# A change to a kernel

A Trainium2 kernel in Tile. Each change is traced through the code before it is run; then its result is given, and at the end why.

## The inputs

From the reference program:

~~~python
D_MODEL = 1024
BATCH = 1
SEQ = 512
DEPTH = 1
DILATED_GROUPS = ((128, 1), (512, 4), (2048, 16))
N_ATT_GROUPS = 3
ATT_HEADS_PER_GROUP = 4
ATT_HEAD_DIM = 128
ATT_WIDTH = N_ATT_GROUPS * ATT_HEADS_PER_GROUP * ATT_HEAD_DIM
ATT_OUT_WIDTH = ATT_HEADS_PER_GROUP * ATT_HEAD_DIM
ATT_Q_BLOCK = 128
ROPE_THETA = 500000.0
ROPE_DIMS = ATT_HEAD_DIM // 4
MLSTM_HEADS = 4
MLSTM_WIDTH = D_MODEL
MLSTM_HEAD_DIM = MLSTM_WIDTH // MLSTM_HEADS
MLSTM_CHUNK = 64
CONV_WIDTH = 4
D_FF = ((8 * D_MODEL // 3 + 127) // 128) * 128
RMS_EPS = 1e-6
COL_SIZES = (ATT_WIDTH, ATT_WIDTH, ATT_WIDTH, 2 * MLSTM_WIDTH, MLSTM_WIDTH, MLSTM_WIDTH,
             MLSTM_HEADS, MLSTM_HEADS, D_MODEL, D_MODEL)
IN_WIDTH = 3 * ATT_WIDTH + 4 * MLSTM_WIDTH + 2 * MLSTM_HEADS + 2 * D_MODEL
DEPTH_2 = 2
N_MIXERS = 2
N_HEADS = 16
HEAD_DIM = 64
N_KV_HEADS = 4
GROUP = N_HEADS // N_KV_HEADS
IDX_HEADS = 8
IDX_DIM = 64
TOPK_MAX = 256
Q_BLOCK = 128
ROPE_THETA_2 = 10000.0
CONV_WIDTH_2 = 3
def setup_inputs(seed=0):
    out = dict(first_inputs(seed))
    for name, value in second_inputs(seed + 1).items():
        if name != "x":
            out[name + "_2"] = value
    return out
def setup_inputs(seed=0):
    import zlib
    import numpy as np
    out = dict(_drawn_inputs(seed))
    spreads = {}
    factors = {'conv_b': 8.0,
     'mlstm_i_bias': 64.0,
     'ffn2_post_g': 3.201,
     'norm1_g_2': 6.359,
     'norm2_g_2': 8.0,
     'attn_q_norm_g_2': 8.0,
     'attn_k_norm_g_2': 8.0,
     'idx_k_ln_g_2': 8.0,
     'idx_k_ln_b_2': 8.0}
    for name, (base, spread) in spreads.items():
        noise = np.random.default_rng([zlib.crc32(name.encode()), seed]).standard_normal(out[name].shape)
        drawn = base * np.exp(spread * noise) if base else spread * noise
        out[name] = __import__('jax').numpy.asarray(drawn.astype(out[name].dtype))
    for name, factor in factors.items():
        out[name] = (out[name] * factor).astype(out[name].dtype)
    return out
~~~

## The kernel

This version passes the check below. Parts that the changes do not touch are left out, as marked.

~~~python
import math
from contextlib import ExitStack
import numpy as np
import concourse.bass as bass
import concourse.tile as tile
from concourse import mybir
from concourse._compat import with_exitstack
F32 = mybir.dt.float32
F32R = mybir.dt.float32r
BF = mybir.dt.bfloat16
I32 = mybir.dt.int32
AF = mybir.ActivationFunctionType
ALU = mybir.AluOpType
AX = mybir.AxisListType
P = 128
S = 512
D = 1024
ND = D // P
NT = S // P
DFF = 2816
EPS = 1e-6
NEG = -1e30
STAGES = ("ffn1", "mix", "ffn2", "dsa", "ffn3", "conv", "ffn4")
MIX_COLS = {}
# ... lines 25 to 29 left out
DSA_COLS = {"q": 0, "k": 1024, "v": 1280, "qi": 1536, "ki": 2048, "wi": 2112}
C_ID, C_INV, C_PERM, C_ZSEL, C_EXP, C_MASK, C_ROPC, C_ROPS, C_END = (
    0, 128, 130, 258, 458, 714, 1866, 2378, 2890)
C_KEEP = C_PERM
# ... lines 34 to 60 left out
class Weights:
    NRAW, NHL = 3, 4
    def __init__(self, nc, raw_pool, hl_pool, aside_pools, plan):
        self.nc, self.rp, self.hp, self.ap = nc, raw_pool, hl_pool, aside_pools
        self.units = []
        self.chunks = []
        for key, src, kt, cols, subs, aside in plan:
            self.chunks.append((src, kt, cols, len(self.units) + len(subs)))
            for s in subs:
                self.units.append((key, len(self.chunks) - 1, s, aside))
        self.raw = {}
        self.parts = {}
        self.n_load = self.n_split = self.n_take = self.n_done = self.n_ring = 0
        self.pool_lo = False
    def _load(self):
        src, kt, cols, _ = self.chunks[self.n_load]
        t = self.rp.tile([P, kt, cols], F32, tag="raw", name=f"raw{self.n_load}")
        self.nc.sync.dma_start(t, src)
        self.raw[self.n_load] = t
        self.n_load += 1
    def _loads(self):
        whole = 0
        if self.n_split < len(self.units):
            whole = self.units[self.n_split][1]
        else:
            whole = len(self.chunks)
        while self.n_load < min(len(self.chunks), whole + self.NRAW):
            self._load()
    def pump(self, most=None):
        nc = self.nc
        todo = len(self.units) if most is None else most
        while self.n_split < min(len(self.units), self.n_done + 2 * self.NHL) and todo:
# ... lines 93 to 100 left out
            hi, lo = (p.tile(shape, F32R, tag=t, name=f"{t}{self.n_split}") for p, t in pools)
# ... lines 102 to 108 left out
    def take(self, key):
        if self.n_split <= self.n_take:
            self.pump()
        assert self.units[self.n_take][0] == key, (self.units[self.n_take][0], key)
        got = self.parts.pop(self.n_take)
        self.n_take += 1
        return got
    def done(self):
        self.n_ring -= not self.units[self.n_done][3]
        self.n_done += 1
        self.pump()
def chunk_T(key, w, k0, kt, c0, cols, aside=False):
    src = w[k0 * P:(k0 + kt) * P, c0:c0 + cols].rearrange("(k p) c -> p k c", p=P)
    subs = [(0, kt, c, min(c + P, cols)) for c in range(0, cols, P)]
    return (key, src, kt, cols, subs, aside)
def chunk_N(key, w, k0, kt, c0, cols):
    src = w[k0 * P:(k0 + kt) * P, c0:c0 + cols].rearrange("(k p) c -> p k c", p=P)
    subs = [(k, k + 2, 0, cols) for k in range(0, kt, 2)]
    return (key, src, kt, cols, subs, False)
HALVES = ((0, 12), (12, 10))
def plan_out(key, w):
    plan = [chunk_T(key, w, 0, ND, c, 256) for c in range(0, D - 256, 256)]
    plan.append(chunk_T(key, w, 0, ND, D - 256, P))
    return plan + [chunk_T(key, w, k, ND // 2, D - P, P, True) for k in (0, ND // 2)]
def plan_ffn(n, wg, wu, wd, aside=True):
    plan = []
    for t0, nt in HALVES:
# ... lines 136 to 146 left out
def plan_mix(A):
    w = A["w_in"][0]
    C = MIX_COLS
# ... lines 150 to 156 left out
    def qk(n):
        return [chunk_T("mix", w, 0, ND, C["qk"] + o + 256 * n, 256) for o in (0, 1024)]
# ... lines 159 to 171 left out
def plan_dsa(A):
    w = A["attn_w_in_2"][0]
    C = DSA_COLS
    plan = [chunk_T("dsa", w, 0, ND, C["ki"], 72)]
    plan += [chunk_T("dsa", w, 0, ND, C["qi"] + 256 * c, 256) for c in range(2)]
    plan.append(chunk_T("dsa", w, 0, ND, C["k"], 256))
    plan += [chunk_T("dsa", w, 0, ND, C["q"] + 256 * c, 256) for c in range(4)]
    plan.append(chunk_T("dsa", w, 0, ND, C["v"], 256))
    return plan + plan_out("dsa", A["attn_w_out_2"][0])
def plan_conv(A):
    w = A["conv_w_in_2"][0]
    plan = []
    for d in range(0, ND, 2):
        for n in (1, 2, 0):
            plan.append(chunk_T("conv", w, 0, ND, D * n + P * d, 256))
    return plan + plan_out("conv", A["conv_w_out_2"][0])
@with_exitstack
def body(ctx: ExitStack, tc: tile.TileContext, A: dict, consts: bass.AP, out: bass.AP,
# ... lines 190 to 193 left out
    cp = ctx.enter_context(tc.tile_pool(name="cst", bufs=1))
    bp = ctx.enter_context(tc.tile_pool(name="big", bufs=1))
    rawp = ctx.enter_context(tc.tile_pool(name="raw", bufs=Weights.NRAW))
    hlp = ctx.enter_context(tc.tile_pool(name="hl", bufs=Weights.NHL))
    tp = ctx.enter_context(tc.tile_pool(name="tmp", bufs=4))
    sp = ctx.enter_context(tc.tile_pool(name="side", bufs=2))
    sp1 = ctx.enter_context(tc.tile_pool(name="side1", bufs=2))
    cl = ctx.enter_context(tc.tile_pool(name="col", bufs=8))
    pmm = ctx.enter_context(tc.tile_pool(name="pmm", bufs=4, space=bass.MemoryType.PSUM))
    pbg = ctx.enter_context(tc.tile_pool(name="pbg", bufs=1, space=bass.MemoryType.PSUM))
    uniq = [0]
    def nm(s):
        uniq[0] += 1
        return f"{s}_{uniq[0]}"
    def big(tag, dt=F32, shape=(P, S)):
        return bp.tile(list(shape), dt, tag=tag, name=nm(tag))
    def tmp(shape=(P, S), dt=F32):
        return tp.tile(list(shape), dt, tag="t", name=nm("t"))
    def side(tag, shape, dt=F32):
        return sp.tile(list(shape), dt, tag=tag, name=nm(tag))
    def colt(shape=(P, 4)):
        return cl.tile(list(shape), F32, tag="col", name=nm("col"))
    def pm():
        return pmm.tile([P, S], F32, tag="mm", name=nm("mm"))
    def pb(tag):
        return pbg.tile([P, 1024], F32, tag=tag, name=nm(tag))
# ... lines 220 to 225 left out
        elif st in ("ffn3", "ffn4"):
# ... lines 227 to 234 left out
    W = Weights(nc, rawp, hlp, (((sp, "ada_w"), (sp, "ada_w")), ((sp1, "wide"), (sp1, "wide"))), plan)
    xn = {}
    for j in range(NT):
        for h in range(2):
            xn[j, h] = big(f"U{2 * j + h}")
            nc.sync.dma_start(xn[j, h], A["x"][0, P * j:P * (j + 1), S * h:S * (h + 1)])
    cst = cp.tile([P, C_KEEP], F32, tag="cst", name="cst")
    nc.scalar.dma_start(cst, consts[:, 0:C_KEEP])
    ident = cst[:, C_ID:C_ID + P]
    masks = cp.tile([P, 1152], BF, tag="masks", name="masks")
    nc.gpsimd.dma_start(masks, consts[:, C_MASK:C_MASK + 1152])
    dram = ctx.enter_context(tc.tile_pool(name="dram", bufs=1, space=bass.MemoryType.DRAM))
    inv_col, sgn_col = cst[:, C_INV:C_INV + 1], cst[:, C_INV + 1:C_INV + 2]
    W.pump()
    ones = cp.tile([P, P], F32, tag="ones", name="ones")
    nc.vector.memset(ones, 1.0)
    mhalf = cp.tile([P, 4], F32, tag="mhalf", name="mhalf")
    nc.vector.memset(mhalf, -0.5)
# ... lines 253 to 255 left out
    for n in ("ffn1_pre_g", "ffn1_post_g", "mix_pre_g", "mix_post_g", "ffn2_pre_g", "ffn2_post_g",
              "mlstm_head_g", "conv_b", "norm1_g_2", "norm2_g_2", "conv_w_2"):
        a = A[n]
        if n == "conv_w_2":
            a = a[0]
        r = a.shape[0] * a.shape[1] // P
        nc.scalar.dma_start(rowsA[at:at + r, :], a.rearrange("l (r p) -> (l r) p", p=P))
        colA[n] = at
# ... lines 264 to 268 left out
    nc.scalar.dma_start(rowsB[64:72, :], A["c_2"].rearrange("l (r p) -> (l r) p", p=P))
    for i, n in enumerate(("attn_q_norm_g_2", "attn_k_norm_g_2", "idx_k_ln_g_2", "idx_k_ln_b_2")):
        for h in range(2):
            nc.scalar.dma_start(rowsB[72 + i:73 + i, 64 * h:64 * h + 64], A[n])
    gb = cp.tile([P, 1], F32, tag="gb", name="gb")
    nc.vector.memset(gb, 0.0)
    nc.scalar.dma_start(gb[0:4, :], A["mlstm_i_bias"].rearrange("o h -> h o"))
    nc.scalar.dma_start(gb[32:36, :], A["mlstm_f_bias"].rearrange("o h -> h o"))
    cA = cp.tile([P, P], F32, tag="cA", name="cA")
    cB = cp.tile([P, P], F32, tag="cB", name="cB")
    for rows, cols in ((rowsA, cA), (rowsB, cB)):
        ps = pm()
        nc.tensor.transpose(ps[:, :P], rows, ident)
        nc.vector.tensor_copy(cols, ps[:, :P])
    def gcol(n, d, n_cols=1):
        c = colA[n] + d
        return cA[:, c:c + n_cols]
    half_post = {}
    for n in ("ffn1_post_g", "ffn2_post_g"):
        half_post[n] = cp.tile([P, ND], F32, tag="h" + n, name="h" + n)
        nc.vector.tensor_scalar(half_post[n], gcol(n, 0, ND), 0.5, None, op0=ALU.mult)
    X = [big(f"X{d}") for d in range(ND)]
    table = [None]
    def act(o, i, f, **kw):
        want = "nle" if f in (AF.Exp, AF.Ln) else "silu" if f == AF.Silu else "sig" if f == AF.Sigmoid else "sin" if f == AF.Sin else None
        if want is not None and want != table[0]:
            if want == "nle":
                nc.scalar.preload_act_table_set("natural_log_exp_and_others")
            table[0] = want
        nc.scalar.activation(o, i, f, **kw)
    csilu = cp.tile([P, ND], F32, tag="csilu", name="csilu")
    act(csilu, cB[:, 64:72], AF.Silu)
    class Sums:
        def __init__(self):
            self.acc = self.r = None
            self.n = [0, 0]
            self.rest = {}
            self.work = {}
        def square(self, t, h=None):
            c = cols_of(h)
            if self.n[h or 0] == 0:
                self.acc = self.acc or side("acc", (P, S))
                sq = self.acc
            else:
                sq = side("sq", (P, S))
            nc.scalar.activation(sq[:, c], t[:, c], AF.Square)
            for i in (0, 1) if h is None else (h,):
                self.n[i] += 1
            return sq
        def add(self, t, final, eng=None, h=None, sq=None):
            c = cols_of(h)
            sq = sq or self.square(t, h)
            if final:
                self.rest[h] = sq
            elif sq is not self.acc:
                (eng or nc.vector).tensor_tensor(self.acc[:, c], self.acc[:, c], sq[:, c], op=ALU.add)
        def gather(self, h=None):
            ps = pb("B" if h else "A")
            blocks = range(NT) if h is None else range(2 * h, 2 * h + 2)
            rest = {j: self.rest.get(j // 2, self.rest.get(None)) for j in blocks}
            todo = [(j, self.acc, rest[j] is None) for j in blocks]
            todo += [(j, rest[j], True) for j in blocks if rest[j] is not None]
            for i, (j, t, stop) in enumerate(todo):
                nc.tensor.matmul(ps[:, P * j:P * (j + 1)], t[:, P * j:P * (j + 1)], ones, start=i == 0,
                                 stop=stop, skip_group_check=True)
            v, y = colt(), colt()
            c = slice(blocks[0], blocks[-1] + 1)
            nc.vector.tensor_scalar(v[:, c], ps[:, P * blocks[0]:P * blocks[-1] + 1:P], 1.0 / D, EPS,
                                    op0=ALU.mult, op1=ALU.add)
            nc.gpsimd.tensor_tensor(y[:, c], v[:, c], mhalf[:, c], op=ALU.pow)
            self.work[h] = ps, blocks, c, v, y
        def root(self, h=None):
            _, _, c, v, y = self.work[h]
            z = colt()
            self.r = self.r or colt()
            nc.vector.tensor_tensor(z[:, c], y[:, c], y[:, c], op=ALU.mult)
            nc.vector.scalar_tensor_tensor(z[:, c], v[:, c], -0.5, z[:, c], op0=ALU.mult, op1=ALU.mult)
            nc.vector.scalar_tensor_tensor(self.r[:, c], z[:, c], 1.5, y[:, c], op0=ALU.add, op1=ALU.mult)
        def spread(self, h=None):
            ps, blocks = self.work[h][:2]
            for j in blocks:
                nc.tensor.matmul(ps[:, S + P * j:S + P * (j + 1)], self.r[:, j:j + 1].to_broadcast([P, P]),
                                 ident, start=True, stop=True)
            return ps[:, S:2 * S]
    def cols_of(h):
        return slice(0, S) if h is None else slice(256 * h, 256 * h + 256)
    def mm3(ps, whi, wlo, hhi, hlo, start, stop):
        nc.tensor.matmul(ps, whi, hhi, start=start, stop=False)
        nc.tensor.matmul(ps, whi, hlo, start=False, stop=False)
        nc.tensor.matmul(ps, wlo, hhi, start=False, stop=stop)
    side_work = []
    slow_work = []
    deferred = []
    def step():
        todo, deferred[:] = deferred[:], []
        for f in todo:
            f()
        if side_work:
            try:
                next(side_work[0])
            except StopIteration:
                side_work.pop(0)
    def slow_step():
        if slow_work:
            try:
                next(slow_work[0])
            except StopIteration:
                slow_work.pop(0)
    def finish_side():
        while side_work or deferred:
            step()
    def one_T(key, rhs, m=P):
        hi, lo = W.take(key)
        ps = pm()
        n = len(rhs)
        for k in range(n):
            mm3(ps[:m], hi[:, k, :], lo[:, k, :], rhs[k][0], rhs[k][1], k == 0, k == n - 1)
        return ps
    beside = []
    def proj_T(key, n, rhs, evac, group=0, m=P, late=None, got=None, end=None):
        K = len(rhs)
        if group:
            parts = [W.take(key) for _ in range(group)]
            pss = [pm() for _ in range(group)]
            def products(c, ks, h):
                (hi, lo), ps, t = parts[c], pss[c], cols_of(h)
                for k in ks:
                    mm3(ps[:hi.shape[2], t], hi[:, k, :], lo[:, k, :], rhs[k][0][:, t], rhs[k][1][:, t],
                        k == 0, k == K - 1)
# ... lines 398 to 412 left out
            for c, ps in enumerate(pss):
                products(c, range(cut, K), 1)
                if late and c == 0:
                    late.root()
                    W.done()
                    continue
                step()
                if late and c == 1:
                    got(late.spread())
                    evac(0, pss[0])
                evac(c, ps)
                while late and len(deferred) > 1:
                    deferred.pop(0)()
                W.done()
        for c in range(group, n):
            if end and c == n - 1:
                two = [W.take(key), W.take(key)]
                def products(ps, ks, h):
                    t = cols_of(h)
                    for k in ks:
                        (hi, lo), kk = two[k // (K // 2)], k % (K // 2)
                        mm3(ps[:, t], hi[:, kk, :], lo[:, kk, :], rhs[k][0][:, t], rhs[k][1][:, t], k == 0, k == K - 1)
                last_in_halves(products, K, lambda ps, h: evac(c, ps, h), end)
                W.done()
                W.done()
# ... lines 438 to 442 left out
            slow_step()
    def last_in_halves(products, K, evac, sums):
        p0, p1 = pm(), pm()
        products(p0, range(K), 0)
        evac(p0, 0)
        products(p1, range(K // 2), 1)
        sums().gather(0)
        products(p1, range(K // 2, K), 1)
        sums().root(0)
        evac(p1, 1)
    def in_halves(sums, make, between=None):
        todo = between or [lambda: sums.gather(1), lambda: sums.root(1)]
        Rs = big("R")
        for _ in half_maker(sums, make, 0, Rs):
            if todo:
                todo.pop(0)()
        beside.append(lambda: [None for _ in half_maker(sums, make, 1, Rs)])
    def half_maker(sums, make, h, Rs):
        R = sums.spread(h)
        t = cols_of(h)
        nc.scalar.copy(Rs[:, t], R[:, t])
        made = [make(d, h, R, Rs) for d in range(ND)]
        next(made[0])
        for d in range(ND):
            if d + 1 < ND:
                next(made[d + 1])
            next(made[d])
            if d:
                next(made[d - 1], None)
            if d == ND - 1:
                next(made[d], None)
            yield
    def proj_N(key, kt, lhs, evac, mids=()):
        pss = [pm() for _ in range(NT)]
        for k0 in range(0, kt, 2):
            hi, lo = W.take(key)
# ... lines 479 to 481 left out
            for k, j in order:
                ahi, alo = lhs(k, j)
                s, e = k == 0, k == kt - 1
                nc.tensor.matmul(pss[j], ahi, hi[:, k - k0, :], start=s, stop=False)
                nc.tensor.matmul(pss[j], ahi, lo[:, k - k0, :], start=False, stop=False)
                nc.tensor.matmul(pss[j], alo, hi[:, k - k0, :], start=False, stop=e)
                if e and j < len(mids) and mids[j]:
                    mids[j]()
            step()
# ... lines 491 to 495 left out
    def split(hi, lo, src):
        nc.scalar.copy(hi, src)
        nc.vector.tensor_tensor(lo, src, hi.bitcast(F32), op=ALU.subtract)
    def h_tiles():
        return [(big(f"H{d}", F32R), big(f"L{d}", F32R)) for d in range(ND)]
    xs = [None]
    def x_square(d, h=None):
        if d == 0 and not h:
            xs[0] = Sums()
        return xs[0].square(X[d], h)
    def x_done(d, h=None, soon=True, sq=None):
        sq = sq or x_square(d, h)
        xs[0].add(X[d], d == ND - 1 and (soon or h == 1), nc.gpsimd if d < 5 or h is not None else nc.vector, h, sq)
    def gain_only(n):
        H = h_tiles()
        def make(d, h=None):
            hi, lo = H[d]
            g, t = gcol(n, d), cols_of(h)
            nc.scalar.activation(hi[:, t], X[d][:, t], AF.Copy, scale=g)
            return lambda: nc.vector.scalar_tensor_tensor(lo[:, t], X[d][:, t], g, hi.bitcast(F32)[:, t],
                                                          op0=ALU.mult, op1=ALU.subtract)
        return H, make
    def to_sbuf(ps, tag):
        t = big(tag)
        nc.scalar.copy(t, ps)
        return t
    left_over = []
    def times_norm(out, a, d, t, R, Rs):
        if d % 2:
            nc.gpsimd.tensor_tensor(out, a, Rs[:, t], op=ALU.mult)
        else:
            nc.vector.tensor_tensor(out, a, R[:, t], op=ALU.mult)
    def normed(gains, shift):
        H = h_tiles()
        def make(d, h, R, Rs):
            t = cols_of(h)
            hi, lo = H[d]
            xr = tmp()[:, t]
            times_norm(xr, X[d][:, t], d, t, R, Rs)
            yield
            nc.vector.tensor_scalar(xr, xr, gains(d), shift(d), op0=ALU.mult, op1=ALU.add)
            nc.scalar.copy(hi[:, t], xr)
            yield
            nc.vector.tensor_tensor(lo[:, t], xr, hi.bitcast(F32)[:, t], op=ALU.subtract)
        in_halves(xs[0], make, left_over)
        return H
    def ffn(key, H, late, down, end, closing=None):
        R = None
        def got(ps):
            nonlocal R
            R = to_sbuf(ps, "R")
        for half, (t0, nt) in enumerate(HALVES):
            acts = [(big(f"U{2 * i}", F32R), big(f"U{2 * i + 1}", F32R)) for i in range(nt)]
            sil = {}
            def evac(c, ps):
                q, up, i = c // 4, (c % 4) // 2, c % 2
                if not up:
                    s = tmp()
                    if late is not None:
                        nc.vector.tensor_tensor(s, ps, R, op=ALU.mult)
                        act(s, s, AF.Silu)
                    else:
                        act(s, ps, AF.Silu)
                    sil[2 * q + i] = s
                else:
                    s = sil.pop(2 * q + i)
                    nc.vector.tensor_tensor(s, s, ps, op=ALU.mult)
                    if late is not None:
                        nc.gpsimd.tensor_tensor(s, s, R, op=ALU.mult)
                    split(*acts[2 * q + i], s)
            proj_T(key, 2 * nt, H, evac, group=0 if half else 4, late=None if half else late, got=got)
            kh = nt // 2
            def products(ps, parts, ks, h=None):
                t = cols_of(h)
                for k in ks:
                    (hi, lo), kk = parts[k // kh], k % kh
                    mm3(ps[:, t], hi[:, kk, :], lo[:, kk, :], acts[k][0][:, t], acts[k][1][:, t], k == 0, k == nt - 1)
            for dp in range(0, ND - 2, 2):
                pss = [pm(), pm()]
                for part in range(2):
                    for i in range(2):
                        got = {part: W.take(key)}
                        if part and leaving:
                            give(leaving.pop(0))
                        products(pss[i], got, range(part * kh, part * kh + kh))
# ... lines 581 to 584 left out
            for d in (ND - 2, ND - 1):
                if half and end and d == ND - 1:
                    for _ in closing or ():
                        pass
                    got = [W.take(key), W.take(key)]
                    last_in_halves(lambda ps, ks, h: products(ps, got, ks, h), nt,
                                   lambda ps, h: down(half, d, ps, h), end)
                    W.done()
                    W.done()
                    break
                ps = pm()
                for part in range(2):
                    got = {part: W.take(key)}
                    if part and leaving:
                        give(leaving.pop(0))
                    products(ps, got, range(part * kh, part * kh + kh))
# ... lines 601 to 603 left out
                    slow_step()
                    if half and closing:
                        next(closing, None)
    def post_norm(F, sums, gains, more=None):
        def make(d, h, R, Rs):
            t = cols_of(h)
            times_norm(F[d][:, t], F[d][:, t], d, t, R, Rs)
            yield
            nc.vector.scalar_tensor_tensor(X[d][:, t], F[d][:, t], gains(d), X[d][:, t], op0=ALU.mult, op1=ALU.add)
            lo = more(d, h) if more else None
            square = x_square(d, h)
            yield
            if lo:
                lo()
            x_done(d, h, not more, square)
        if more:
            in_halves(sums, make)
            return
        Rs = big("U23")
        first = half_maker(sums, make, 0, Rs)
        next(first)
        sums.gather(1)
        next(first)
        sums.root(1)
        for _ in first:
            pass
        second = half_maker(sums, make, 1, Rs)
        next(second)
        next(second)
        xs[0].gather(0)
        next(second)
        xs[0].root(0)
        next(second)
        def go_on():
            next(second)
        left_over.extend([go_on] * 3 + [lambda: (next(second), next(second, None), xs[0].gather(1)),
                                        lambda: None, lambda: xs[0].root(1)])
    def ffn_block1(n, H, following):
        F = [None] * ND
        sums = Sums()
        def down(half, d, ps, h=None):
            t = cols_of(h)
            if half == 0:
                F[d] = big(f"F{d}")
                nc.scalar.copy(F[d], ps)
            else:
                nc.vector.tensor_tensor(F[d][:, t], F[d][:, t], ps[:, t], op=ALU.add)
                sums.add(F[d], d == ND - 1, nc.gpsimd if d < 5 else nc.vector, h)
        def closing():
            while slow_work:
                slow_step()
                yield
            if not following and "dsa" in stages:
                yield from modulation_end()
        ffn(n, H, xs[0], down, lambda: sums, closing())
        H, make = gain_only(following) if following else (None, None)
        hp = half_post[f"{n}_post_g"]
        post_norm(F, sums, lambda d: hp[:, d:d + 1], make)
        return H
    arow = cp.tile([P, P], F32, tag="arow", name="arow")
    modc = cp.tile([P, 96], F32, tag="modc", name="modc")
    gsc = cp.tile([P, 4, ND], F32, tag="gsc", name="gsc")
    def modulation(layers=(0, 1)):
        todo = [(layer, cg, k) for layer in layers for cg in range(8) for k in range(ND)]
        loaded = {}
        def load(i):
            if i < len(todo):
                layer, cg, k = todo[i]
                loaded[i] = side("ada_w", (P, 768))
                nc.gpsimd.dma_start(loaded[i], A["ada_w_2"][layer, k * P:(k + 1) * P, 768 * cg:768 * (cg + 1)])
        waiting = []
        def reduce(layer, cg, acc):
            ps = pb("A")
            nc.tensor.matmul(ps[0:1, 0:512], ones[:, 0:1], acc[:, 0:512], start=True, stop=True)
            nc.tensor.matmul(ps[0:1, 512:768], ones[:, 0:1], acc[:, 512:768], start=True, stop=True)
            for h in range(2):
                row = side("sq", (P, S))
                nc.scalar.copy(row[0:1, 0:384], ps[0:1, 384 * h:384 * (h + 1)])
                r0 = 48 * layer + 6 * cg + 3 * h
                nc.sync.dma_start(arow[r0:r0 + 3, :], row[0:1, 0:384])
        load(0)
        for i, (layer, cg, k) in enumerate(todo):
            load(i + 1)
            w = loaded.pop(i)
            if k == 0:
                acc = sp1.tile([P, 768], F32, tag="wide", name=nm("wide"))
                nc.vector.tensor_scalar(acc, w, csilu[:, 0:1], None, op0=ALU.mult)
            else:
                nc.vector.scalar_tensor_tensor(acc, w, csilu[:, k:k + 1], acc, op0=ALU.mult, op1=ALU.add)
            if k == 3 and waiting:
                reduce(*waiting.pop())
            if k == ND - 1:
                waiting.append((layer, cg, acc))
            yield
        while waiting:
            reduce(*waiting.pop())
    def modulation_end():
        br = tmp((96, P))
        nc.sync.dma_start(br, A["ada_b_2"].rearrange("l (r p) -> (l r) p", p=P))
        nc.vector.tensor_tensor(br, arow[0:96], br, op=ALU.add)
        yield
        ps = pm()
        nc.tensor.transpose(ps[:, 0:96], br, ident[0:96, 0:96])
        nc.vector.tensor_copy(modc, ps[:, 0:96])
        for layer in range(2):
            for i, n in enumerate(("norm1_g_2", "norm2_g_2")):
                sc = modc[:, 48 * layer + 24 * i + 8:48 * layer + 24 * i + 16]
                nc.vector.scalar_tensor_tensor(gsc[:, 2 * layer + i, :], sc, 1.0,
                                               gcol(n, ND * layer, ND), op0=ALU.add, op1=ALU.mult)
    def mod(layer, what, d):
        c = 48 * layer + 8 * what + d
        return modc[:, c:c + 1]
    def ada_norm(layer, i):
        return normed(lambda d: gsc[:, 2 * layer + i, d:d + 1], lambda d: mod(layer, 3 * i, d))
    def gated(layer, i):
        def add(d, ps, h=None):
            t = cols_of(h)
            nc.vector.scalar_tensor_tensor(X[d][:, t], ps[:, t], mod(layer, 3 * i + 2, d), X[d][:, t],
                                           op0=ALU.mult, op1=ALU.add)
        return add
    final_stage = stages[-1]
    leaving = []
    def give(d):
        ps = pb("B")
        for j in range(NT):
            nc.tensor.transpose(ps[:, P * j:P * (j + 1)], X[d][:, P * j:P * (j + 1)], ident)
        o = tmp((P, NT, P))
        nc.scalar.copy(o, ps[:, 0:S])
        nc.sync.dma_start(out[0, :, P * d:P * (d + 1)].rearrange("(j p) c -> p j c", p=P), o)
    def ffn_block2(key, layer, is_last):
        H = ada_norm(layer, 1)
        add = gated(layer, 1)
        def down(half, d, ps, h=None):
            add(d, ps, h)
            if half:
                if is_last:
                    leaving.append(d)
                else:
                    x_done(d, h)
        ffn(key, H, None, down, None if is_last else lambda: xs[0])
        while leaving:
            give(leaving.pop(0))
    def conv_block(layer):
        H = ada_norm(layer, 0)
        add = gated(layer, 0)
        Z = [(big(f"U{2 * i}", F32R), big(f"U{2 * i + 1}", F32R)) for i in range(ND)]
        hold = {}
        def evac(c, ps):
            dp, what, i = c // 6, (c % 6) // 2, c % 2
            d = 2 * dp + i
            if what == 0:
                hold[i] = tmp()
                nc.scalar.copy(hold[i], ps)
            elif what == 1:
                t = hold[i]
                nc.vector.tensor_tensor(t, t, ps, op=ALU.mult)
                y = tmp()
                c0 = colA["conv_w_2"]
                w = [cA[:, c0 + ND * j + d:c0 + ND * j + d + 1] for j in range(3)]
                nc.scalar.activation(y, t, AF.Copy, scale=w[2])
                nc.vector.scalar_tensor_tensor(y[:, 1:], t[:, :S - 1], w[1], y[:, 1:], op0=ALU.mult, op1=ALU.add)
                nc.vector.scalar_tensor_tensor(y[:, 2:], t[:, :S - 2], w[0], y[:, 2:], op0=ALU.mult, op1=ALU.add)
                hold[i] = y
            else:
                y = hold.pop(i)
                nc.vector.tensor_tensor(y, y, ps, op=ALU.mult)
                split(*Z[d], y)
        proj_T("conv", 24, H, evac, group=4)
        def evac_out(d, ps, h=None):
            add(d, ps, h)
            x_done(d, h)
        proj_T("conv", ND, Z, evac_out, end=lambda: xs[0])
    def rstd_wide(out, v, t, scale, bias):
        act(t, v, AF.Ln, scale=scale, bias=bias)
        act(out, t, AF.Exp, scale=-0.5)
    def mixer(H, following):
        xsum = xs[0]
        keep = dram.tile([ND, P, S], F32, name="keep_x")
# ... lines 782 to 784 left out
        acol = cp.tile([P, NT, 4], F32, tag="acol", name="acol")
        gates_out = {}
        def gate_rows():
# ... lines 788 to 810 left out
            M = t2[0:4]
# ... lines 812 to 824 left out
        R = None
        rcol = cp.tile([P, 2, 4], F32, tag="rcol", name="rcol")
        def norms(ps):
            nonlocal R
            R = to_sbuf(ps, "R")
            for d in range(ND):
                nc.sync.dma_start(keep[d], X[d])
            nc.vector.tensor_copy(rcol[:, 0], xsum.r)
            ps = pb("B")
            for r in range(4):
                nc.tensor.transpose(ps[:, P * r:P * (r + 1)], R[:, r:S:4], ident)
            nc.vector.tensor_copy(rcol[:, 1], ps[:, 0:S:P])
# ... lines 837 to 839 left out
        QK = {}
        def att_heads(hh):
# ... lines 842 to 861 left out
            def transposed(pr):
                ps = pb("B")
                for b in range(6):
                    nc.tensor.transpose(ps[:, P * b:P * (b + 1)], pr[:, P * b:P * (b + 1)], ident)
                pt = sp1.tile([P, 768], F32, tag="wide", name=nm("wide"))
                nc.scalar.copy(pt, ps[:, 0:768])
                return ps[:, 768:896], pt
            def values(r, ps, pt):
                vs = [va[0, x] for x in range(4)] + [va[1, r], va[2, r]]
                for b, v in enumerate(vs):
                    nc.tensor.matmul(ps, v[:, vc], pt[:, P * b:P * (b + 1)], start=(b == 0), stop=(b == 5))
                hi, lo = att[hh]
                nc.scalar.copy(hi[:, r:S:4], ps)
                nc.vector.tensor_tensor(lo[:, r:S:4], ps, hi.bitcast(F32)[:, r:S:4], op=ALU.subtract)
# ... lines 876 to 908 left out
            def evac(c, ps, hh=hh):
                t = QK[hh][c]
                nc.vector.tensor_tensor(t.rearrange("p (r n) -> p n r", r=4), ps.rearrange("p (n r) -> p n r", r=4),
                                        R.rearrange("p (n r) -> p n r", r=4), op=ALU.mult)
                x1 = t[0:32]
                t1, t2 = tmp(), side("sq", (P, S))
                nc.vector.stream_shuffle(t2[0:32], x1, [(i + 16) % 32 for i in range(32)])
                nc.gpsimd.tensor_tensor(t1[0:32], x1, ropc[0:32], op=ALU.mult)
                nc.gpsimd.tensor_tensor(t2[0:32], t2[0:32], rops[0:32], op=ALU.mult)
                deferred.append(lambda: nc.vector.tensor_tensor(x1, t1[0:32], t2[0:32], op=ALU.add))
# ... lines 919 to 926 left out
        def evac_ga(d, ps):
            part[d] = big(f"X{d}")
            nc.vector.tensor_tensor(part[d], ps, R, op=ALU.mult)
        proj_T("mix", ND, H, evac_ga)
        def att_gates():
            for d in range(ND):
                act(part[d], part[d], AF.Sigmoid)
                if d % 4 == 3:
                    yield
        side_work.append(att_gates())
        qk = {}
        def qk_tile(n, i, is_k):
            o = 4 * n + i + 2 * is_k
            return big(f"U{o}" if o < 12 else f"U{o + 8}")
        def evac_qk(n):
            def evac(c, ps):
                is_k, i = c // 2, c % 2
                t = 8 * is_k + 2 * n + i
                x, y = tmp(), qk_tile(n, i, is_k)
                w = [cB[:, 16 * j + t:16 * j + t + 1] for j in range(4)]
                b = gcol("conv_b", t)
                nc.vector.tensor_tensor(x, ps, R, op=ALU.mult)
                nc.scalar.activation(y, x, AF.Identity, scale=w[3], bias=b)
                for sh in (1, 2, 3):
                    nc.vector.scalar_tensor_tensor(y[:, sh:], x[:, :S - sh], w[3 - sh], y[:, sh:],
                                                   op0=ALU.mult, op1=ALU.add)
                qk[n, is_k, i] = y
# ... lines 954 to 982 left out
            def score(ps, o, j):
                for i in range(2):
                    nc.tensor.matmul(ps[:, o:o + S - P * j], k[i][:, P * j:P * (j + 1)], q[i][:, P * j:],
                                     start=(i == 0), stop=(i == 1))
            def weigh(t, ps):
                nc.vector.scalar_tensor_tensor(t, ps, 1.0 / 16.0, t, op0=ALU.mult, op1=ALU.mult)
# ... lines 989 to 1046 left out
        def sig(c, ps):
            s = gated_by[c] = tmp()
            nc.vector.tensor_tensor(s, ps, R, op=ALU.mult)
            act(s, s, AF.Sigmoid)
        proj_T("mix", ND, att, lambda d, ps: nc.vector.tensor_tensor(part[d], part[d], ps, op=ALU.mult))
        ML = [None] * ND
# ... lines 1053 to 1061 left out
            def tag(j, is_k):
                o = 4 * n + j + 2 * is_k
                return f"U{o}" if o < 12 else f"U{o + 8}"
# ... lines 1065 to 1072 left out
            def evac_ml(c, ps):
                d = dp + c
                s = gated_by.pop(c)
                nc.vector.tensor_tensor(s, s, ps, op=ALU.mult)
                e = nc.vector if d >= ND - 2 else nc.gpsimd
                e.tensor_tensor(part[d], part[d], s, op=ALU.add)
            def merge(some):
                for d in some:
                    merged[d] = (big(f"H{d}", F32R), big(f"L{d}", F32R))
                    split(*merged[d], part[d])
                    X[d] = big(f"X{d}")
                    nc.sync.dma_start(X[d], keep[d])
# ... lines 1085 to 1088 left out
        F = [None] * ND
        sums = Sums()
        def evac_out(d, ps, h=None):
            t = cols_of(h)
            if not h:
                F[d] = big(f"F{d}")
            nc.scalar.copy(F[d][:, t], ps[:, t])
            sums.add(F[d], d == ND - 1, nc.gpsimd if d < 5 else nc.vector, h)
        proj_T("mix", ND, merged, evac_out, group=4, end=lambda: sums)
        H, make = gain_only(following) if following else (None, None)
# ... lines 1099 to 1110 left out
        for _ in range(6):
# ... lines 1112 to 1117 left out
        for o, turn, add in ((cos, 0.25, math.pi / 2), (sin, 0.0, 0.0)):
# ... lines 1119 to 1132 left out
    def newton(y, v, scale, t):
        nc.vector.tensor_tensor(t, y, y, op=ALU.mult)
        nc.vector.scalar_tensor_tensor(t, v, -0.5 * scale, t, op0=ALU.mult, op1=ALU.mult)
        nc.vector.scalar_tensor_tensor(y, t, 1.5, y, op0=ALU.add, op1=ALU.mult)
    def dsa_block(layer):
        some = sp1.tile([P, 768], F32, tag="wide", name="dsa_consts")
        nc.scalar.dma_start(some[:, 0:C_MASK - C_ZSEL], consts[:, C_ZSEL:C_MASK])
        H = ada_norm(layer, 0)
        cos, sin = trig["cos"], trig["sin"]
        wscale = 8.0 ** -0.5 * 64.0 ** -0.5
        def rope(raw, n=P, then=None):
            t = tmp()[0:n]
            for a in range(0, n, 64):
                nc.sync.dma_start(t[a:a + 32], raw[a + 32:a + 64])
                nc.sync.dma_start(t[a + 32:a + 64], raw[a:a + 32])
            nc.gpsimd.tensor_tensor(raw, raw, cos[0:n], op=ALU.mult)
            def rest():
                nc.gpsimd.tensor_tensor(t, t, sin[0:n], op=ALU.mult)
                nc.vector.tensor_tensor(raw, raw, t, op=ALU.add)
                if then:
                    deferred.append(then)
            deferred.append(rest)
        QI = [big(f"U{i}") for i in range(4)]
        kiA, kiB = big("U4"), big("U5")
        KZ = [(big(f"U{6 + 2 * g}"), big(f"U{7 + 2 * g}")) for g in range(4)]
# ... lines 1158 to 1160 left out
        def evac_qi(c, ps):
            nc.scalar.copy(QI[c], ps)
            rope(QI[c])
        ready = []
        wcol = cp.tile([P, P], F32, tag="arow", name="wcol")[:, 0:8 * NT].rearrange("p (j h) -> p j h", h=8)
        def evac_ki(c, ps):
# ... lines 1167 to 1169 left out
            def rest():
# ... lines 1171 to 1179 left out
                nc.scalar.activation(v, x, AF.Square)
                def more():
                    p2 = pb("A")[:, 0:S]
                    nc.tensor.matmul(p2[0:64], ones[0:64, 0:64], v, start=True, stop=True)
                    nc.vector.tensor_scalar(v, p2[0:64], 1.0 / 64, EPS, op0=ALU.mult, op1=ALU.add)
                    act(y, v, AF.Ln)
                    act(y, y, AF.Exp, scale=-0.5)
                    newton(y, v, 1.0, side("acc", (P, S))[0:64])
                    nc.vector.tensor_tensor(x, x, y, op=ALU.mult)
                    nc.vector.tensor_scalar(x, x, cB[0:64, 74:75], cB[0:64, 75:76], op0=ALU.mult, op1=ALU.add)
                    def last():
                        nc.scalar.copy(kiA[0:64], x)
                        nc.scalar.copy(kiB[64:128], x)
                        ready.append(True)
                    rope(x, 64, last)
# ... lines 1195 to 1201 left out
        TAKEN = -3e38
# ... lines 1203 to 1251 left out
        def squares(t, ps, start, stop):
            sq = side("acc", (P, S))
            nc.scalar.activation(sq, ps, AF.Square)
            def add():
                nc.tensor.matmul(ss[0:20, 0:S] if t >= 2 else ss[0:20, S:2 * S], zsel[:, t, :], sq,
                                 start=start, stop=stop)
            deferred.append(lambda: deferred.append(add))
        kraw = [big("F5"), big("F0")]
        def evac_k(c, ps):
# ... lines 1261 to 1264 left out
            def rest():
                v, y = tmp()[0:4], sp1.tile([P, 768], F32, tag="wide", name=nm("wide"))[0:4, 0:S]
# ... lines 1267 to 1269 left out
                newton(y, v, 1.0, tmp()[0:4])
                def more():
                    for t in range(2):
                        p1 = pm()
                        nc.tensor.matmul(p1, kexp[t], y, start=True, stop=True)
                        o = kraw[t]
                        nc.vector.tensor_tensor(o, o, p1, op=ALU.mult)
                        def last(t=t, o=o):
                            for i, (a, b) in ((0, KZ[2 * t]), (1, KZ[2 * t + 1])):
                                nc.scalar.copy(a[0:64], o[64 * i:64 * i + 64])
                                nc.scalar.copy(b[64:128], o[64 * i:64 * i + 64])
                        rope(o, then=last)
# ... lines 1282 to 1286 left out
        Q = [big(f"U{14 + i}") for i in range(8)]
        def evac_q(c, ps):
            nc.scalar.activation(Q[c], ps, AF.Copy, scale=cB[:, 72:73])
            squares(2 + c, ps, c == 0, c == 7)
            rope(Q[c])
        V = [big("F6"), big("F7")]
        def evac_v(c, ps):
            raw = tmp()
            nc.scalar.copy(raw, ps)
            def rest():
                pt = pm()
                for j in range(NT):
                    nc.tensor.transpose(pt[:, P * j:P * (j + 1)], raw[:, P * j:P * (j + 1)], ident)
                for jj in range(2):
                    nc.scalar.copy(V[jj].rearrange("p (j c) -> p j c", j=2)[:, :, P * c:P * (c + 1)],
                                   pt[:, 256 * jj:256 * (jj + 1)].rearrange("p (j c) -> p j c", j=2))
            deferred.append(rest)
# ... lines 1304 to 1307 left out
        ps = pm()
# ... lines 1309 to 1316 left out
        O = [(big(f"H{i}", F32R), big(f"L{i}", F32R)) for i in range(8)]
# ... lines 1318 to 1339 left out
        def transposed(u):
            j, hp = units[u]
            n = P * (j + 1)
            ps = pb("AB"[u % 2])
            trans[u] = []
            for i, pr in enumerate(probs.pop(u)):
                for b in range(j + 1):
                    nc.tensor.transpose(ps[:, S * i + P * b:S * i + P * (b + 1)], pr[:, P * b:P * (b + 1)], ident)
            for i in range(2):
                pt = side("ada_w", (P, 768)) if i else sp1.tile([P, 768], F32, tag="wide", name=nm("wide"))
                nc.scalar.copy(pt[:, 0:n], ps[:, S * i:S * i + n])
                trans[u].append(pt)
# ... lines 1352 to 1376 left out
        add = gated(layer, 0)
        def evac_out(d, ps, h=None):
            add(d, ps, h)
            x_done(d, h)
        proj_T("dsa", ND, O, evac_out, group=4, end=lambda: xs[0])
    pre = {"ffn1": "ffn1_pre_g", "mix": "mix_pre_g", "ffn2": "ffn2_pre_g"}
    H, make = gain_only(pre[stages[0]]) if stages[0] in pre else (None, None)
    for d in range(ND):
        ps = pm()
# ... lines 1386 to 1393 left out
        for _ in modulation(mod_layers):
# ... lines 1395 to 1398 left out
    for n, st in enumerate(stages):
        following = pre.get(stages[n + 1]) if n + 1 < len(stages) else None
        if st in ("ffn1", "ffn2"):
# ... lines 1402 to 1405 left out
            H = ffn_block1(st, H, following)
        elif st == "mix":
            H = mixer(H, following)
# ... lines 1409 to 1431 left out
_INS = ['x', 'ffn1_pre_g', 'ffn1_w_gate', 'ffn1_w_up', 'ffn1_w_down', 'ffn1_post_g', 'mix_pre_g',
# ... lines 1433 to 1438 left out
def build(inputs, first=0, last=len(STAGES)):
    import concourse.bacc as bacc
    nc = bacc.Bacc("TRN2", target_bir_lowering=False, num_devices=1)
    arrays, A = {}, {}
    for name in _INS:
        a = np.ascontiguousarray(inputs[name])
        arrays[f"in_{name}_dram"] = a
        A[name] = nc.dram_tensor(f"in_{name}_dram", a.shape, mybir.dt.from_np(a.dtype), kind="ExternalInput").ap()
    arrays["consts_dram"] = shape_constants()
    consts = nc.dram_tensor("consts_dram", arrays["consts_dram"].shape, F32, kind="ExternalInput").ap()
    out = nc.dram_tensor("out_0_dram", (1, S, D), F32, kind="ExternalOutput").ap()
# ... lines 1450 to 1452 left out
def kernel(**inputs):
    from concourse.bass_utils import run_bass_kernel_spmd
    nc, arrays = build(inputs)
    r = run_bass_kernel_spmd(nc, [arrays], core_ids=[0])
    return r.results[0]["out_0_dram"]
~~~

## The check

Each version is built for the chip and then run in the instruction-level simulator with its race detector on. The run must end, and the outputs must be finite and agree with the reference within bounds. A version can fail by a data race, a semaphore race, a deadlock, NaN or inf, wrong values, a read of memory that it has not written, or a refusal by the build. The simulator fills memory that was never written with NaN and refuses most reads of bytes that still belong to an earlier tile. Tile gives a tile its slot at its first write; tiles of one tag take their slots in the order in which the code first writes them, while other ready work may be reordered; a deadlock over slots is found when the kernel is built. The race detector takes semaphore waits and drains, with what follows from them, as order. Queue order serves between TensorE's matmuls and transposes, except in the row-tile case below; on another engine it does not order a compute instruction's write after an earlier compute instruction's read, whatever the distance. It also counts as data races, when nothing orders them, two engines on one PSUM bank and 32-partition quadrant, reads included; two matmuls from different row tiles of one tiling mode into one bank and quadrant; and two Pool instructions in which different Q7 cores both read or both write the same 16 partitions, the cores being counted from each operand's start partition. A wait on an engine's compute instruction covers its earlier compute instructions. Most reads of SBUF or PSUM bytes last written under another tensor's name are refused, padding included.

## Change 1, to the kernel above

~~~diff
--- before.py
+++ after.py
@@ -275,11 +275,11 @@
     nc.scalar.dma_start(gb[0:4, :], A["mlstm_i_bias"].rearrange("o h -> h o"))
     nc.scalar.dma_start(gb[32:36, :], A["mlstm_f_bias"].rearrange("o h -> h o"))
     cA = cp.tile([P, P], F32, tag="cA", name="cA")
-    cB = cp.tile([P, P], F32, tag="cB", name="cB")
+    cB = cp.tile([P, 76], F32, tag="cB", name="cB")
     for rows, cols in ((rowsA, cA), (rowsB, cB)):
         ps = pm()
         nc.tensor.transpose(ps[:, :P], rows, ident)
-        nc.vector.tensor_copy(cols, ps[:, :P])
+        nc.vector.tensor_copy(cols, ps[:, :cols.shape[1]])
     def gcol(n, d, n_cols=1):
         c = colA[n] + d
         return cA[:, c:c + n_cols]
@@ -299,8 +299,9 @@
     csilu = cp.tile([P, ND], F32, tag="csilu", name="csilu")
     act(csilu, cB[:, 64:72], AF.Silu)
     class Sums:
-        def __init__(self):
+        def __init__(self, idle=False):
             self.acc = self.r = None
+            self.idle = pm() if idle else None
             self.n = [0, 0]
             self.rest = {}
             self.work = {}
@@ -318,19 +319,26 @@
         def add(self, t, final, eng=None, h=None, sq=None):
             c = cols_of(h)
             sq = sq or self.square(t, h)
-            if final:
+            if self.idle and h == 0:
+                self.to_columns(self.idle, [(j, sq, final) for j in (0, 1)], self.n[0] == 1)
+            elif final:
                 self.rest[h] = sq
             elif sq is not self.acc:
                 (eng or nc.vector).tensor_tensor(self.acc[:, c], self.acc[:, c], sq[:, c], op=ALU.add)
+        def to_columns(self, ps, todo, start=True):
+            for i, (j, t, stop) in enumerate(todo):
+                nc.tensor.matmul(ps[:, P * j:P * (j + 1)], t[:, P * j:P * (j + 1)], ones, start=start and i == 0,
+                                 stop=stop, skip_group_check=True)
         def gather(self, h=None):
-            ps = pb("B" if h else "A")
             blocks = range(NT) if h is None else range(2 * h, 2 * h + 2)
             rest = {j: self.rest.get(j // 2, self.rest.get(None)) for j in blocks}
             todo = [(j, self.acc, rest[j] is None) for j in blocks]
             todo += [(j, rest[j], True) for j in blocks if rest[j] is not None]
-            for i, (j, t, stop) in enumerate(todo):
-                nc.tensor.matmul(ps[:, P * j:P * (j + 1)], t[:, P * j:P * (j + 1)], ones, start=i == 0,
-                                 stop=stop, skip_group_check=True)
+            if self.idle and h == 0:
+                ps = self.idle
+            else:
+                ps = pb("B" if h else "A")
+                self.to_columns(ps, todo)
             v, y = colt(), colt()
             c = slice(blocks[0], blocks[-1] + 1)
             nc.vector.tensor_scalar(v[:, c], ps[:, P * blocks[0]:P * blocks[-1] + 1:P], 1.0 / D, EPS,
@@ -346,6 +354,8 @@
             nc.vector.scalar_tensor_tensor(self.r[:, c], z[:, c], 1.5, y[:, c], op0=ALU.add, op1=ALU.mult)
         def spread(self, h=None):
             ps, blocks = self.work[h][:2]
+            if ps is self.idle:
+                ps = pb("A")
             for j in blocks:
                 nc.tensor.matmul(ps[:, S + P * j:S + P * (j + 1)], self.r[:, j:j + 1].to_broadcast([P, P]),
                                  ident, start=True, stop=True)
@@ -451,12 +461,19 @@
         sums().root(0)
         evac(p1, 1)
     def in_halves(sums, make, between=None):
-        todo = between or [lambda: sums.gather(1), lambda: sums.root(1)]
+        todo = [lambda: sums.gather(1), lambda: sums.root(1)]
         Rs = big("R")
+        def second():
+            for _ in half_maker(sums, make, 1, Rs):
+                pass
+        if between:
+            beside.extend([lambda: None] * 3 + todo + [second])
+            todo = between
+        else:
+            beside.append(second)
         for _ in half_maker(sums, make, 0, Rs):
             if todo:
                 todo.pop(0)()
-        beside.append(lambda: [None for _ in half_maker(sums, make, 1, Rs)])
     def half_maker(sums, make, h, Rs):
         R = sums.spread(h)
         t = cols_of(h)
@@ -499,9 +516,9 @@
     def h_tiles():
         return [(big(f"H{d}", F32R), big(f"L{d}", F32R)) for d in range(ND)]
     xs = [None]
-    def x_square(d, h=None):
+    def x_square(d, h=None, idle=False):
         if d == 0 and not h:
-            xs[0] = Sums()
+            xs[0] = Sums(idle)
         return xs[0].square(X[d], h)
     def x_done(d, h=None, soon=True, sq=None):
         sq = sq or x_square(d, h)
@@ -611,7 +628,7 @@
             yield
             nc.vector.scalar_tensor_tensor(X[d][:, t], F[d][:, t], gains(d), X[d][:, t], op0=ALU.mult, op1=ALU.add)
             lo = more(d, h) if more else None
-            square = x_square(d, h)
+            square = x_square(d, h, not more)
             yield
             if lo:
                 lo()
@@ -636,8 +653,7 @@
         next(second)
         def go_on():
             next(second)
-        left_over.extend([go_on] * 3 + [lambda: (next(second), next(second, None), xs[0].gather(1)),
-                                        lambda: None, lambda: xs[0].root(1)])
+        left_over.extend([go_on] * 3 + [lambda: (next(second), next(second, None))])
     def ffn_block1(n, H, following):
         F = [None] * ND
         sums = Sums()
@@ -661,6 +677,7 @@
         post_norm(F, sums, lambda d: hp[:, d:d + 1], make)
         return H
     arow = cp.tile([P, P], F32, tag="arow", name="arow")
+    brow = []
     modc = cp.tile([P, 96], F32, tag="modc", name="modc")
     gsc = cp.tile([P, 4, ND], F32, tag="gsc", name="gsc")
     def modulation(layers=(0, 1)):
@@ -690,17 +707,20 @@
                 nc.vector.tensor_scalar(acc, w, csilu[:, 0:1], None, op0=ALU.mult)
             else:
                 nc.vector.scalar_tensor_tensor(acc, w, csilu[:, k:k + 1], acc, op0=ALU.mult, op1=ALU.add)
+            if (layer, cg, k) == (1, 6, 0):
+                brow.append(big("U22", F32, (96, P)))
+                nc.gpsimd.dma_start(brow[0], A["ada_b_2"].rearrange("l (r p) -> (l r) p", p=P))
             if k == 3 and waiting:
                 reduce(*waiting.pop())
             if k == ND - 1:
                 waiting.append((layer, cg, acc))
             yield
+        yield
         while waiting:
             reduce(*waiting.pop())
     def modulation_end():
         br = tmp((96, P))
-        nc.sync.dma_start(br, A["ada_b_2"].rearrange("l (r p) -> (l r) p", p=P))
-        nc.vector.tensor_tensor(br, arow[0:96], br, op=ALU.add)
+        nc.vector.tensor_tensor(br, arow[0:96], brow[0], op=ALU.add)
         yield
         ps = pm()
         nc.tensor.transpose(ps[:, 0:96], br, ident[0:96, 0:96])
~~~

### Trace

1. The diff, hunk by hunk.
- `cB` shrinks from 128 to 76 columns; its evacuating copy takes `cols.shape[1]` columns.
- `Sums.__init__` gains `idle`, which takes a `pm()` tile (tag "mm", 4 slots).
- `add` gains a branch for `self.idle and h == 0`. The matmul loop moves into `to_columns`, and `gather` reuses `self.idle` for h == 0.
- `spread` takes a new `pb("A")` when the work tile is `idle`.
- `in_halves` queues three empty entries, gather, root and the second half on `beside` when `between` is non-empty.
- `x_square` forwards `idle`; `post_norm` passes `not more`.
- `left_over` loses its gather and root entries.
- `brow` is a (96, 128) tile on tag U22, loaded from `ada_b_2` by a Pool DMA at (layer, cg, k) = (1, 6, 0). `modulation` yields once more, and `modulation_end` reads `brow[0]`.

2. Is any column of `cB` at 76 or above read? Printed readers use `16 * j + t` with j ≤ 3 and t ≤ 15, so at most 63; `64:72`; `72:73`; `74:75`; `75:76`. Rows 72 to 75 of `rowsB` receive the four q/k/idx vectors. The loop over `cA` copies 128 columns and that over `cB` copies 76, so shapes match. Nothing printed goes past 75, and this closes.

3. Who creates an idle `Sums`? `post_norm` calls `x_square(d, h, not more)`. `more` is `make`, which is None only when `following` is None. After "ffn2" comes "dsa", and `pre` has no "dsa", so `ffn_block1("ffn2", ...)` takes this path in the full program. At d = 0, h = 0, `xs[0] = Sums(True)`. At d = 0, h = 1, `not h` is false and the same object stays. `sums` for F is built with `Sums()` and keeps the old path.

4. Which matmul into the idle bank carries start? The line is `self.to_columns(self.idle, [...], self.n[0] == 1)`, and `to_columns` uses `start=start and i == 0`. So the first `add` needs `n[0]` to be exactly 1. `n[0]` is raised by `square`, not by `add`, so the order of squares and adds decides.

5. Running `half_maker(sums, make, 0, Rs)` by hand. `make` has three parts: times_norm, yield; the X update and `x_square`, yield; `x_done`.
- Before the loop: `next(made[0])` runs times_norm 0.
- d = 0: `next(made[1])` runs times_norm 1. `next(made[0])` runs the X update and square 0, giving `n[0]` = 1. `if d:` is false, so no add.
- d = 1: `next(made[2])`; `next(made[1])` runs square 1, giving `n[0]` = 2. Then `next(made[0], None)` runs `x_done(0)`, hence `add` for d = 0 with `n[0] == 1` false.
- d = 4: square 4 makes `n[0]` = 5, then add 3 sees 5.
- d = 7: square 7 makes `n[0]` = 8; add 6 sees 8; then `next(made[7], None)` runs add 7, also seeing 8.

So the value 1 is never seen by any `add`. All 16 matmuls (8 tiles, j = 0 and 1) run with `start=False`.

6. Does another path give the flag? `x_done` passes the ready `square`, so `sq = sq or self.square(t, h)` adds no count. `gather(0)` with `self.idle` takes `ps = self.idle` and skips `to_columns`. `skip_group_check=True` sets no start. No memset of the idle tile is printed. Nothing clears the bank.

7. What does the bank hold then? By the Trainium skill's PSUM page, a matmul without `first_mm` adds where the written-bit is set and overwrites where it is clear. The bits belong to the physical bank, so a new tile inherits them. Tag "mm" has four slots, all long in use by the time ffn2 ends. `last_in_halves` takes `p0` and `p1`, and the d = 6 down product took one before them; the idle tile is the next tile of the tag. Its slot previously held an earlier [128, 512] product. Such products write all 512 columns in groups of `mm3`, whose first matmul starts (`k == 0`), so their bits stay set. The 16 new matmuls therefore add sums of squares onto that old product.

8. Does it reach an output? `gather(0)` reads columns 0 and 128 of the idle bank by step P, scales by 1/D, adds EPS and raises to the power -0.5 through `mhalf`; `root(0)` refines against the same wrong `v`. `spread(0)` broadcasts `self.r` for tokens 0 to 255 into the DSA norm. The stale addend is an unnormalised projection value, differing per partition, so each token's scale is off by its own amount. A negative sum would even make the power non-finite, but the squares of 1024 entries make a negative total unlikely. DSA's top-k selection then works on the wrong scores.

9. Could the fault first show as a refusal? The later Vector read takes bytes most recently written under the idle tile's own name, by the matmuls. Whether the accumulate itself counts as a read of the earlier tile is not settled by the printed lines; the skill states that the chip raises no error and gives wrong numbers.

10. Remaining places. The idle tile is written before any later "mm" tile and released after the Vector read in `gather(0)`, with no printed circular wait. In `spread`, `pb("A")` is the next "A" tile after the F sums' half 0, whose last reader comes earlier in code. `todo` aliases `left_over`: four entries drained over eight yields, before `beside` runs gather(1) on "B". The lines of `proj_T` that drain `beside` are left out, as are those that schedule `modulation`, so the moment `brow` takes U22 cannot be placed against ffn2's first half.

11. Weighing. The missing start flag is certain on every schedule. It sits on the main path, with finite stale data added to the mean square of half the tokens. The forecast is wrong values. A refusal for stale bytes is the next most likely form, and a U22 slot cycle is only possible.

Verdict before the run: it gives wrong values (chance of passing: 4 in 100).

### Result

The version read memory that it had not written, or went out of bounds.

~~~text
RuntimeError: Attempt to read data for psum tensor mm_1146_10909 (id: 322) accessed memory that's potentially conflicting with
  - mm_1132_10766 (line 217, id: 317)
~~~

## Trying a fix

Steps 4 to 7 found the fault: no `add` sees `self.n[0] == 1`. `mm_1146_10909` (id 322), evidently the idle tile, accumulates over bytes of `mm_1132_10766` (id 317, line 217, `pm`). Only the first added square needs the start; `sq is self.acc` marks it whatever the count.

~~~diff
--- before.py
+++ after.py
@@ -321,5 +321,5 @@
             sq = sq or self.square(t, h)
             if self.idle and h == 0:
-                self.to_columns(self.idle, [(j, sq, final) for j in (0, 1)], self.n[0] == 1)
+                self.to_columns(self.idle, [(j, sq, final) for j in (0, 1)], sq is self.acc)
             elif final:
                 self.rest[h] = sq
~~~

For d = 0 the square is `self.acc`, so its j = 0 matmul clears the bank's bits and its j = 1 matmul overwrites; the seven later squares are "sq" tiles and accumulate. Tile counts and slots do not change, and the failing version already built. The remaining risk is a second fault behind this one, likely in the left-out drain of `beside` or the timing of `brow` on U22. Neither shows a printed contradiction, so passing is favoured. Chance of passing: 85 in 100.

The patched version passed the check.

The pass confirms that the missing start was the fault, and the patch cures it: the d = 0 square now clears the idle bank's bits and the seven later ones add to it. No order is added and no part of the change is given up. No other printed line needs the same mend. The run tested no other hunk alone, so `brow` on U22 and the new `beside` entries are not proven singly, and the patched version was not run on a chip.

## Why change 1 failed

The deciding rule is the check's: most reads of SBUF or PSUM bytes last written under another tensor's name are refused. A matmul without start adds where the written-bit is set, and that add reads the old bytes. Before the change `gather` issued its own matmuls with `start=i == 0`, so the first of them cleared the bits of the bank that it used.

A chip would be harmed (not run): the Trainium skill's PSUM page says a group whose first matmul lacks `first_mm` accumulates onto what is there where the bit is set, with no error.

The trace in hindsight. Steps 4 to 6 decide the case, and their counts hold. The weak places are step 9, which left open "whether the accumulate itself counts as a read of the earlier tile", and step 11, which ranked wrong values above a refusal. The simulator follows the written-bits of PSUM, so an add onto set bits under a new name is a refused read, and it comes before any value reaches an output.

Step 7 also assumed that the slot's last holder wrote all 512 columns. `last_in_halves` fills only half of each of `p0` and `p1`, and `modulation_end` writes `ps[:, 0:96]`. The message does not say which call drew the holder, so this assumption is unconfirmed rather than shown false.

The U22 lines behind the cycle that step 11 called possible stand unchanged in the patched version, so no such cycle occurred there.

To carry over. When a start flag is tied to a counter, run the software-pipelined loop to see what the counter holds when the first matmul is issued. If no matmul starts a reused PSUM slot and the written-bits there are still set, expect this simulator to refuse the stale read before wrong values appear.
